# A change to a kernel

A Trainium2 kernel in Tile. Each change is traced through the code before it is run; then its result is given, and at the end why.

## The inputs

From the reference program:

~~~python
D_MODEL = 1024
BATCH = 1
SEQ = 512
DEPTH = 2
GRID_W = 64
CTX_LEN = 256
EPS = 1e-6
N_MOD = 6
ATTN_HEADS = 8
ATTN_KV_HEADS = 2
HEAD_DIM = 64
AXIS_DIM = HEAD_DIM // 2
ROPE_THETA = 10000.0
Q_BLOCK = 128
SSM_HEADS = 8
SSM_HEAD_DIM = 64
SSM_D_INNER = SSM_HEADS * SSM_HEAD_DIM
SSM_GROUPS = 2
SSM_STATE = 64
SSM_CONV_W = 3
SSM_CHUNK = 128
SSM_CONV_DIM = SSM_D_INNER + 2 * SSM_GROUPS * SSM_STATE
Q_DIM = ATTN_HEADS * HEAD_DIM
KV_DIM = ATTN_KV_HEADS * HEAD_DIM
IDX_K = Q_DIM
IDX_V = IDX_K + KV_DIM
IDX_Z = IDX_V + KV_DIM
IDX_XBC = IDX_Z + SSM_D_INNER
IDX_DT = IDX_XBC + SSM_CONV_DIM
IN_PROJ_DIM = IDX_DT + 2 * SSM_HEADS
MIX_OUT_DIM = Q_DIM + SSM_D_INNER
SC_CONV_W = 3
FFN_HIDDEN = -(-(8 * D_MODEL) // (3 * 256)) * 256
N_EVEN = (DEPTH + 1) // 2
N_ODD = DEPTH // 2
kernel_name = "hybrid_gqa_ssd_shortconv_dit_block"
~~~

The reference program's inputs, by name, type and shape:

~~~text
x: float32 [1, 512, 1024]
c: float32 [1, 1024]
ctx: float32 [1, 256, 1024]
c_ctx: float32 [1024]
ada_w: float32 [2, 1024, 6144]
ada_b: float32 [2, 6144]
norm_mix: float32 [2, 1024]
norm_ffn: float32 [2, 1024]
ffn_w_gate: float32 [2, 1024, 2816]
ffn_w_up: float32 [2, 1024, 2816]
ffn_w_down: float32 [2, 2816, 1024]
hy_w_in: float32 [1, 1024, 2064]
hy_q_norm: float32 [1, 64]
hy_k_norm: float32 [1, 64]
hy_conv_w: float32 [1, 3, 768]
hy_conv_b: float32 [1, 768]
hy_dt_bias: float32 [1, 2, 8]
hy_a_log: float32 [1, 2, 8]
hy_d_skip: float32 [1, 8]
hy_ssm_norm: float32 [1, 512]
hy_w_out: float32 [1, 1024, 1024]
sc_w_in: float32 [1, 1024, 3072]
sc_conv_w: float32 [1, 3, 1024]
sc_w_out: float32 [1, 1024, 1024]
final_norm: float32 [1024]
~~~

## The kernel

This version passes the check below. Parts that the changes do not touch are left out, as marked.

~~~python
from contextlib import ExitStack
import numpy as np
import concourse.bass as bass
from concourse import mybir
F32 = mybir.dt.float32
F32R = mybir.dt.float32r
I32 = mybir.dt.int32
AF = mybir.ActivationFunctionType
ALU = mybir.AluOpType
AX = mybir.AxisListType
PSUM = bass.MemoryType.PSUM
P = 128
D = 1024
KC = D // P
T = 512
TC = 256
NF = 22
EPS = 1e-6
CHUNKS = 6
NEG = -1e30
VEC = {}
_at = 0
for _name, _n in (("c", 8), ("c_ctx", 8), ("ada_b", 96), ("norm_mix", 16), ("norm_ffn", 16), ("final", 8),
                  ("conv_w", 18), ("conv_b", 6), ("d_skip", 4), ("ssm_norm", 4), ("sc_conv", 24)):
    VEC[_name] = (_at, _n)
    _at += _n
NVEC = _at
ROW = {"dt_bias": (0, 16), "a_log": (16, 16), "q_norm": (32, 64), "k_norm": (96, 64)}
NROW = 160
CON = {"ident": 0, "tri_le": 128, "tri_ge": 256, "neg_f": 384, "neg_b": 512, "ones": 640, "cos": 768, "sin": 896}
NCON = 1024
class Pair:
    def __init__(self, pool, name, nk, n=T):
        self.n = n
        self.tiles = [pool.tile([P, n // TC, nk, TC], F32R, name=f"{name}_{x}") for x in ("hi", "lo")]
    def at(self, k, e=None):
        return [a[:, :, k, :] if e is None else a[:, e, k, :] for a in self.tiles]
    def tok(self, k, c):
        return [a[:, c // 2, k, (c % 2) * P:(c % 2) * P + P] for a in self.tiles]
def halves(ap):
    return ap.rearrange("p (a b) -> p a b", a=2)
class Block:
    def __init__(self, ctx, tc, t):
        self.ctx, self.tc, self.nc, self.t = ctx, tc, tc.nc, t
        self.queue = []
    def pool(self, name, bufs=1, **kw):
        return self.ctx.enter_context(self.tc.tile_pool(name=name, bufs=bufs, **kw))
    def pump(self, n, queue=None):
        queue = self.queue if queue is None else queue
        while n > 0 and queue:
            try:
                next(queue[0])
                n -= 1
            except StopIteration:
                queue.pop(0)
    def split(self, hi, lo, src):
        nc = self.nc
        nc.scalar.copy(hi, src)
        nc.vector.tensor_tensor(lo, src, hi.bitcast(F32), ALU.subtract)
    def weight(self, src, n):
        nc = self.nc
        st = self.wp.tile([P, 1024], F32, name="wst", tag="wst", bufs=3)
        nc.sync.dma_start(out=st[:, :n], in_=src)
        hi = self.wp.tile([P, 1024], F32R, name="whi", tag="whi", bufs=3)
        lo = self.wp.tile([P, 1024], F32R, name="wlo", tag="wlo", bufs=3)
        self.split(hi[:, :n], lo[:, :n], st[:, :n])
        return hi, lo
    def mm3(self, out, a, b, start, stop):
        nc = self.nc
        nc.tensor.matmul(out, lhsT=a[0], rhs=b[0], start=start, stop=False)
        nc.tensor.matmul(out, lhsT=a[0], rhs=b[1], start=False, stop=False)
        nc.tensor.matmul(out, lhsT=a[1], rhs=b[0], start=False, stop=stop)
    def rsqrt(self, pool, v, n):
        nc = self.nc
        y = pool.tile([P, n], F32, name="rs_y", tag=f"rs_y{n}", bufs=2)
        t = pool.tile([P, n], F32, name="rs_t", tag=f"rs_t{n}", bufs=2)
        h = pool.tile([P, n], F32, name="rs_h", tag=f"rs_h{n}", bufs=2)
        nc.vector.tensor_scalar(h.bitcast(I32), v.bitcast(I32), 1, None, ALU.logical_shift_right)
        nc.vector.tensor_scalar(y.bitcast(I32), h.bitcast(I32), -1, 0x5F3759DF, ALU.mult, ALU.add)
        nc.vector.tensor_scalar(h, v, -0.5, None, ALU.mult)
        for _ in range(3):
            nc.vector.tensor_tensor(t, y, y, ALU.mult)
            nc.vector.tensor_tensor(t, t, h, ALU.mult)
            nc.vector.scalar_tensor_tensor(y, t, 1.5, y, ALU.add, ALU.mult)
        return y
    def vec(self, name, i=0, n=None):
        at, m = VEC[name]
        return self.vecs[:, at + i:at + i + (m - i if n is None else n)]
    def row(self, name):
        at, m = ROW[name]
        return self.rows[:, at:at + m]
    def con(self, name, n=128):
        return self.cons[:, CON[name]:CON[name] + n]
    def setup(self):
        nc, t = self.nc, self.t
        self.cp = self.pool("const")
        self.wp = self.pool("weights")
        self.act = Pair(self.pool("hidden"), "act", KC)
        self.ps = self.pool("ps", space=PSUM)
        cp = self.cp
        self.vecs = cp.tile([P, NVEC], F32, name="vecs")
        self.rows = cp.tile([P, NROW], F32, name="rows")
        self.cons = cp.tile([P, NCON], F32, name="cons")
        nc.scalar.dma_start(out=self.vecs, in_=t["vecs"])
        nc.scalar.dma_start(out=self.cons, in_=t["cons"])
        nc.scalar.dma_start(out=self.rows, in_=t["rows"])
        self.ident = self.con("ident")
        self.ident_r = cp.tile([P, P], F32R, name="ident_r")
        self.neg_r = cp.tile([P, 2, P], F32R, name="neg_r")
        nc.gpsimd.tensor_copy(self.ident_r, self.ident)
        nc.gpsimd.tensor_copy(self.neg_r, self.cons[:, CON["neg_f"]:CON["neg_f"] + 256].rearrange("p (a b) -> p a b", a=2))
        self.sc = cp.tile([P, 2, KC], F32, name="silu_c")
        cc = self.vecs[:, 0:16].rearrange("p (a b) -> p a b", a=2)
        th = cp.tile([P, 2, KC], F32, name="silu_t")
        nc.scalar.activation(th, cc, AF.Tanh, scale=0.5)
        nc.vector.tensor_scalar(th, th, 1.0, 0.5, ALU.add, ALU.mult)
        nc.vector.tensor_tensor(self.sc, th, cc, ALU.mult)
        self.mod = cp.tile([P, 2, 6, KC], F32, name="mod")
        self.cmod = cp.tile([P, 2, KC], F32, name="cmod")
        self.gsc = cp.tile([P, 2, 2, KC], F32, name="gsc")
        self.cgsc = cp.tile([P, KC], F32, name="cgsc")
    def psA(self, shape=(P, 512)):
        return self.ps.tile(list(shape), F32, name="psA", tag="A", bufs=3)
    def psV(self, shape=(P, 512)):
        return self.ps.tile(list(shape), F32, name="psV", tag="V", bufs=1)
    def psS(self):
        return self.ps.tile([P, 1024], F32, name="psS", tag="S", bufs=2)
    def ada_first(self, pool, jobs):
        nc, t = self.nc, self.t
        for n, j in enumerate((0, 2, 1, 3)):
            part, half = j // 2, j % 2
            acc = self.psS()
            for q in range(4):
                w = pool.tile([P, 2, 512], F32, name="adaw", tag="adaw", bufs=8)
                nc.sync.dma_start(out=w, in_=t["ada"][0, j, :, 2 * q:2 * q + 2, :])
                for i in range(2):
                    k = 2 * q + i
                    nc.tensor.matmul(acc[0:2, 0:512], lhsT=self.sc[:, :, k], rhs=w[:, i], start=(k == 0), stop=(k == KC - 1))
            if n < len(jobs):
                jobs[n]()
            r2 = pool.tile([2, 512], F32, name="r2", tag="r2", bufs=2)
            nc.scalar.copy(r2, acc[0:2, 0:512])
            cols = self.psA((P, 4, 2))
            for n in range(4):
                nc.tensor.matmul(cols[:, n, :], lhsT=r2[:, n * P:(n + 1) * P], rhs=self.ident[0:2, 0:2],
                                 start=True, stop=True)
            hs = slice(4 * half, 4 * half + 4)
            b = self.vec("ada_b", 4 * j, 4)
            nc.vector.tensor_tensor(self.mod[:, 0, part, hs], cols[:, :, 0], b, ALU.add)
            nc.vector.tensor_tensor(self.cmod[:, part, hs], cols[:, :, 1], b, ALU.add)
            if part == 1:
                g = self.vec("norm_mix", 4 * half, 4)
                nc.vector.scalar_tensor_tensor(self.gsc[:, 0, 0, hs], self.mod[:, 0, 1, hs], 1.0, g, ALU.add, ALU.mult)
                nc.vector.scalar_tensor_tensor(self.cgsc[:, hs], self.cmod[:, 1, hs], 1.0, g, ALU.add, ALU.mult)
                yield half
    def ada_rest(self, pool, layer, parts, eng):
        nc, t = self.nc, self.t
        for part in parts:
            ps = None
            for j in range(2):
                acc = pool.tile([P, 512], F32, name="ada_acc", tag="ada_acc", bufs=1)
                for k in range(KC):
                    w = pool.tile([P, 512], F32, name="ada_st", tag="ada_st", bufs=3)
                    nc.sync.dma_start(out=w, in_=t["ada"][layer, part * 2 + j, :, k, :])
                    c = self.sc[:, 0, k:k + 1]
                    if k == 0:
                        eng.tensor_scalar(acc, w, c, None, ALU.mult)
                    elif eng is nc.gpsimd:
                        eng.tensor_scalar(w, w, c, None, ALU.mult)
                        eng.tensor_tensor(acc, acc, w, ALU.add)
                    else:
                        eng.scalar_tensor_tensor(acc, w, c, acc, ALU.mult, ALU.add)
                    if k % 2 == 1 and k < KC - 1:
                        yield
                ps = self.psA((P, 4))
                for n in range(4):
                    nc.tensor.matmul(ps[:, n:n + 1], lhsT=acc[:, n * P:(n + 1) * P], rhs=self.con("ones", 1),
                                     start=True, stop=True)
                m = self.mod[:, layer, part, 4 * j:4 * j + 4]
                nc.vector.tensor_tensor(m, ps, self.vec("ada_b", layer * 48 + part * 8 + 4 * j, 4), ALU.add)
                if part in (1, 4):
                    g = self.vec("norm_mix" if part == 1 else "norm_ffn", layer * 8 + 4 * j, 4)
                    nc.vector.scalar_tensor_tensor(self.gsc[:, layer, part // 4, 4 * j:4 * j + 4], m, 1.0, g,
                                                   ALU.add, ALU.mult)
                yield
    def rstd(self, pool, xt, n, mean=1.0 / D, eps=EPS, groups=1):
        nc = self.nc
        nt = n // P
        per = xt.shape[1] // groups
        ss = self.psA((P, groups * nt))
        for g in range(groups):
            acc = None
            for k in range(g * per, g * per + per):
                sq = pool.tile([P, n], F32, name="sq", tag=f"sq{n}", bufs=3)
                nc.scalar.activation(sq, xt[:, k, :], AF.Square)
                if k == g * per + per - 1:
                    break
                if acc is None:
                    acc = sq
                else:
                    nc.gpsimd.tensor_tensor(acc, acc, sq, ALU.add)
            with self.tc.manual_schedule(engines={mybir.EngineType.PE}):
                for i in range(nt):
                    for x in (acc, sq):
                        nc.tensor.matmul(ss[:, g * nt + i:g * nt + i + 1], lhsT=x[:, i * P:(i + 1) * P],
                                         rhs=self.con("ones", 1), start=(x is acc), stop=(x is sq))
        v = pool.tile([P, groups * nt], F32, name="rs_v", tag=f"rs_v{groups * nt}", bufs=2)
        nc.vector.tensor_scalar(v, ss, mean, eps, ALU.mult, ALU.add)
        r = self.rsqrt(pool, v, groups * nt)
        out = []
        for g in range(groups):
            rb = self.psA((P, n))
            for i in range(nt):
                nc.tensor.matmul(rb[:, i * P:(i + 1) * P],
                                 lhsT=r[:, g * nt + i:g * nt + i + 1].broadcast_to([P, P]),
                                 rhs=self.ident, start=True, stop=True)
            out.append(rb)
        return out if groups > 1 else out[0]
    def norm_mod(self, pool, xt, n, gsc, sh, hi, lo):
        nc = self.nc
        rb = self.rstd(pool, xt, n)
        for k in range(KC):
            u = pool.tile([P, n], F32, name="nm_u", tag=f"nm_u{n}", bufs=2)
            nc.vector.tensor_tensor(u, xt[:, k, :], rb, ALU.mult)
            if k % 2:
                nc.vector.tensor_scalar(u, u, gsc[:, k:k + 1], sh[:, k:k + 1], ALU.mult, ALU.add)
            else:
                nc.scalar.activation(u, u, AF.Identity, bias=sh[:, k:k + 1], scale=gsc[:, k:k + 1])
            self.split(hi[:, k, :], lo[:, k, :], u)
    def hybrid(self):
        nc, tc, t = self.nc, self.tc, self.t
        h = self.act
        hcp = tc.tile_pool(name="ctx_h", bufs=1, side="right")
        hp = hcp.__enter__()
        hc = Pair(hp, "hc", KC, TC)
        with tc.tile_pool(name="start", bufs=1) as sp:
            ct = sp.tile([P, KC, TC], F32, name="ctxT")
            xt = sp.tile([P, KC, T], F32, name="xT0")
            def load(a, src):
                for k in range(0, KC, 4):
                    nc.sync.dma_start(out=a[:, k:k + 4], in_=t[src][:, k:k + 4])
            def scale(a, n):
                rb = sp.tile([P, n], F32, name="rb", tag=f"rb{n}")
                nc.scalar.copy(rb, self.rstd(sp, a, n))
                for k in range(KC):
                    nc.gpsimd.tensor_tensor(a[:, k], a[:, k], rb, ALU.mult)
            def first():
                load(ct, "ctxT")
                load(xt, "xT")
                scale(ct, TC)
            for half in self.ada_first(sp, [first, lambda: scale(xt, T)]):
                for k in range(4 * half, 4 * half + 4):
                    for a, g, s, o in ((ct, self.cgsc, self.cmod[:, 0], hc), (xt, self.gsc[:, 0, 0], self.mod[:, 0, 0], h)):
                        nc.vector.tensor_scalar(a[:, k], a[:, k], g[:, k:k + 1], s[:, k:k + 1], ALU.mult, ALU.add)
                        self.split(*o.at(k), halves(a[:, k]) if a is xt else a[:, None, k])
        with tc.tile_pool(name="mix", bufs=1) as mp:
            return self.mixer(mp, h, hc, hcp)
    def mixer(self, mp, h, hc, hcp):
        nc, tc, t = self.nc, self.tc, self.t
        kt = [mp.tile([P, 768], F32R, name=f"kt{g}") for g in range(2)]
        vz = mp.tile([P, CHUNKS, 2, 192], F32, name="vz")
        nc.gpsimd.memset(vz, 0.0)
        dt = mp.tile([P, CHUNKS, 16], F32, name="dt")
        qd = mp.tile([P, 4, 8, 2, 64], F32, name="qd")
        self.xd = {}
        scm = tc.tile_pool(name="ssm", bufs=1)
        sm = scm.__enter__()
        ppm = tc.tile_pool(name="proj", bufs=1, side="right")
        pp = ppm.__enter__()
        ada = [self.ada_rest(pp, 0, (2, 3, 4), nc.vector)]
        kvl = [self.psA() for _ in range(3)] + [self.psV()]
        kvc = self.psS()
        kv = [kvc[:, 0:272], kvc[:, 512:784]] + [p[:, 0:272] for p in kvl]
        for q in range(4):
            w = self.weight(t["w_kvd"][:, 2 * q:2 * q + 2, :], 544)
            wv = [a[:, :544].rearrange("p (a b) -> p a b", a=2) for a in w]
            for i in range(2):
                k = 2 * q + i
                for c in range(CHUNKS):
                    self.mm3(kv[c], hc.tok(k, c) if c < 2 else h.tok(k, c - 2), [wv[0][:, i], wv[1][:, i]], k == 0, k == KC - 1)
            self.pump(1, ada)
        ssk = pp.tile([P, CHUNKS, 2], F32, name="ssk")
        ssq = pp.tile([P, 4, 8], F32, name="ssq")
        kn = pp.tile([P, CHUNKS, 2, 64], F32, name="kn")
        qn = qd[:, :, :, 0, :]
        for c in range(CHUNKS):
            k3 = kv[c][:, 0:128].rearrange("p (a b) -> p a b", a=2)
            sq = pp.tile([P, 2, 64], F32, name="ksq", tag="ksq", bufs=2)
            nc.scalar.activation(sq, k3, AF.Square)
            nc.vector.tensor_reduce(ssk[:, c, :], sq, AX.X, ALU.add)
            nc.scalar.copy(kn[:, c], k3)
            nc.vector.tensor_copy(vz[:, c, :, 64:128], kv[c][:, 128:256].rearrange("p (a b) -> p a b", a=2))
            nc.vector.tensor_tensor(dt[:, c, :], kv[c][:, 256:272], self.row("dt_bias"), ALU.add)
        qs = [self.psS(), self.psS()]
        qp = [qs[i // 2][:, (i % 2) * 512:][:, :512] for i in range(4)]
        for q in range(4):
            w = self.weight(t["w_q"][:, 2 * q:2 * q + 2, :], 1024)
            wv = [a.rearrange("p (a b) -> p a b", a=2) for a in w]
            for i in range(2):
                k = 2 * q + i
                for c in range(4):
                    self.mm3(qp[c], h.tok(k, c), [wv[0][:, i], wv[1][:, i]], k == 0, k == KC - 1)
            self.pump(1, ada)
        for c in range(4):
            q3 = qp[c].rearrange("p (a b) -> p a b", a=8)
            sq = pp.tile([P, 8, 64], F32, name="qsq", tag="qsq", bufs=1)
# ... lines 307 to 310 left out
        xf = sm.tile([P, 4, T], F32, name="xf")
        zf = sm.tile([P, 4, T], F32, name="zf")
        bf = sm.tile([P, T], F32, name="bf")
        cf = sm.tile([P, T], F32, name="cf")
        xtok = sm.tile([P, CHUNKS, T], F32, name="xtok")
        btok = sm.tile([P, CHUNKS, 2, 2, 64], F32, name="btok")
        cw = sm.tile([P, 24], F32, name="half_conv")
        at = VEC["conv_w"][0]
        nc.vector.tensor_scalar(cw, self.vecs[:, at:at + 24], 0.5, None, ALU.mult)
        for j in range(10):
# ... lines 321 to 329 left out
            if j < 6:
# ... lines 331 to 333 left out
                if pc is not None:
                    dc = pp.tile([P, TC], F32, name="ctx_f", tag="ctx_f", bufs=1)
                    self.conv_silu(pp, dc, pc, cw, j, TC)
                    self.to_tok(j, dc, 0, 2, xtok, btok)
            else:
                th = pp.tile([P, T], F32, name="cs_t", tag=f"cs_t{T}", bufs=2)
# ... lines 340 to 348 left out
        scm2 = tc.tile_pool(name="ssm2", bufs=1)
        sm = scm2.__enter__()
        apm = tc.tile_pool(name="attn", bufs=1, side="right")
# ... lines 352 to 354 left out
        for _ in range(3):
# ... lines 356 to 364 left out
    def heads_prep(self, mp, pp, ssk, ssq, kn, qn, kt, qd):
# ... lines 366 to 371 left out
        for nm in ("k_norm", "q_norm"):
            g = self.row(nm)
            tt = pp.tile([P, 4, 4, 32], F32, name=nm + "_tab")
# ... lines 375 to 378 left out
        for c in range(CHUNKS):
            kd = pp.tile([P, 2, 2, 64], F32, name="kd", tag="kd", bufs=2)
# ... lines 381 to 404 left out
    def head_rstd(self, pool, ss, n):
        nc = self.nc
        v = pool.tile([P, n], F32, name=f"hr{n}")
        nc.vector.tensor_scalar(v, ss, 1.0 / 64, EPS, ALU.mult, ALU.add)
        return self.rsqrt(pool, v, n)
    def rope(self, pool, dst, src, tab, nh):
# ... lines 411 to 414 left out
        for i, j in ((0, 1), (2, 3)):
            u = pool.tile([P, nh, 32], F32, name="rp_u", tag=f"rp_u{nh}", bufs=2)
            v = pool.tile([P, nh, 32], F32, name="rp_v", tag=f"rp_v{nh}", bufs=2)
# ... lines 418 to 423 left out
    def conv_silu(self, pool, dst, ps, cw, j, n):
        nc = self.nc
        acc = pool.tile([P, n], F32, name="cs_a", tag=f"cs_a{n}", bufs=2)
        th = pool.tile([P, n], F32, name="cs_t", tag=f"cs_t{n}", bufs=2)
        nc.scalar.activation(acc, ps, AF.Identity, bias=cw[:, 18 + j:19 + j], scale=cw[:, 6 + j:7 + j])
        nc.vector.scalar_tensor_tensor(acc[:, 1:n], ps[:, 0:n - 1], cw[:, j:j + 1], acc[:, 1:n], ALU.mult, ALU.add)
        nc.vector.scalar_tensor_tensor(acc[:, 0:n - 1], ps[:, 1:n], cw[:, 12 + j:13 + j], acc[:, 0:n - 1],
                                       ALU.mult, ALU.add)
        nc.scalar.activation(th, acc, AF.Tanh)
        nc.vector.scalar_tensor_tensor(dst, th, 1.0, acc, ALU.add, ALU.mult)
# ... lines 434 to 446 left out
    def ssd(self, mp, sm, m, dt, xf, zf, bf, cf, xtok, btok):
        nc, tc = self.nc, self.tc
        f96 = lambda n: mp.tile([P, CHUNKS, 16], F32, name=n)
        aneg = mp.tile([P, 16], F32, name="aneg")
# ... lines 451 to 468 left out
        with tc.manual_schedule(engines={mybir.EngineType.PE}):
            nc.tensor.matmul(ap[:, 0, :, 0:8], lhsT=self.con("tri_le"), rhs=dta[:, :, 0:8], start=True, stop=True)
            nc.tensor.matmul(ap[:, 0, :, 8:16], lhsT=self.con("tri_ge"), rhs=dta[:, :, 8:16], start=True, stop=True)
            nc.tensor.matmul(ap[:, 1], lhsT=self.con("ones"), rhs=dta, start=True, stop=True)
# ... lines 473 to 481 left out
        nhi = mp.tile([P, CHUNKS, 16], F32R, name="nhi")
        nlo = mp.tile([P, CHUNKS, 16], F32R, name="nlo")
        self.split(nhi, nlo, nacs)
        cdup = [sm.tile([P, T], F32, name=f"cdup{g}") for g in range(2)]
# ... lines 486 to 488 left out
        hin = [sm.tile([P, 512], F32, name=f"hin{c}") for c in range(4)]
        yield
        spm = tc.tile_pool(name="chunk", bufs=1)
        sp = spm.__enter__()
        hrun = sp.tile([P, 4, P], F32, name="hrun", tag="ce", bufs=2).rearrange("p a b -> p (a b)")
        held = sp.tile([P, 4, P], F32, name="held", tag="ce", bufs=2).rearrange("p a b -> p (a b)")
        def states(c, dirs):
            out = []
            for g in range(2):
                xw = sp.tile([P, 2, 4, 64], F32, name="xw", tag="xw", bufs=2)
# ... lines 499 to 525 left out
        for g, e, ps in st0:
# ... lines 527 to 553 left out
        with tc.tile_pool(name="gate", bufs=1) as sp:
# ... lines 555 to 557 left out
            for j in range(4):
                u = sp.tile([P, T], F32, name="yu", tag="yu", bufs=2)
# ... lines 560 to 562 left out
    def ssd_unit(self, sp, c, g, dt, acs, nhi, nlo, ea, bf, cf, cdup, hin, xtok, xf, y):
# ... lines 564 to 567 left out
        cbs = sp.tile([P, P], F32, name="cbs", tag="cbs", bufs=2)
# ... lines 569 to 571 left out
        ed = sp.tile([P, 4, 2, 64], F32, name="ed", tag="ed", bufs=1)
# ... lines 573 to 587 left out
        lx = sp.tile([P, 2, 4, P], F32, name="lx", tag="lx", bufs=2)
# ... lines 589 to 600 left out
        ce = sp.tile([P, 4, P], F32, name="ce", tag="ce", bufs=2)
# ... lines 602 to 613 left out
    def attn_queries(self, ap, qd, hf, pr):
        nc = self.nc
        tp = self.psA((P, 2, 2, P))
        for hh in range(2):
            for i in range(2):
                nc.tensor.transpose(out=tp[:, hh, i], in_=qd[:, 2 * hf + i, 2 * pr + hh].rearrange("p a b -> p (a b)"),
                                    identity=self.ident)
        qh = [ap.tile([P, 2, 2, P], F32R, name=n, tag=n, bufs=2) for n in ("q_hi", "q_lo")]
        self.split(qh[0], qh[1], tp)
        return qh
    def attn_scores(self, ap, qh, kt, hh):
        nc, tc = self.nc, self.tc
        out = []
        for i in range(2):
            s = self.psS()
            with tc.manual_schedule(engines={mybir.EngineType.PE}):
                for c0, n in ((0, 512), (512, 256)):
                    for x in range(2):
                        nc.tensor.matmul(s[:, c0:c0 + n], lhsT=qh[x][:, hh, i], rhs=kt[:, c0:c0 + n],
                                         start=(x == 0), stop=(x == 1))
            sv = s[:, 0:768]
            mx = ap.tile([P, 1], F32, name="mx", tag="mx", bufs=4)
            nc.vector.tensor_reduce(mx, sv, AX.X, ALU.max)
            nc.vector.tensor_scalar(mx, mx, -0.125, None, ALU.mult)
            e = ap.tile([P, 768], F32, name="ex", tag="ex", bufs=4)
            sm = ap.tile([P, 1], F32, name="sm", tag="sm", bufs=4)
            nc.scalar.activation(e, sv, AF.Exp, bias=mx, scale=0.125, accum_out=sm)
            nc.vector.reciprocal(sm, sm)
            nc.vector.tensor_scalar(e, e, sm, None, ALU.mult)
            out.append(e)
        return out
    def attn_values(self, ap, ps, vz, av, hh):
        nc = self.nc
        vs = slice(64, 192) if hh == 0 else slice(0, 128)
        for c in range(0, CHUNKS, 2):
            tp = self.psA((P, 2, 2, P))
            for a in range(2):
                for i in range(2):
                    nc.tensor.transpose(out=tp[:, a, i], in_=ps[i][:, (c + a) * P:(c + a + 1) * P], identity=self.ident)
            pt = ap.tile([P, 2, 2, P], F32, name="pt", tag="pt", bufs=3)
            (nc.vector.tensor_copy if c == 2 else nc.scalar.copy)(pt, tp)
            for a in range(2):
                kc = c + a + 2 if c < 4 else c + a - 4
                nc.tensor.matmul(av, lhsT=vz[:, kc, vs], rhs=pt[:, a], start=(hh == 0 and c + a == 0),
                                 stop=(hh == 1 and c + a == CHUNKS - 1))
    def attention(self, ap, m, qd, kt, vz):
        heads = [(hf, pr, hh) for hf in range(2) for pr in range(4) for hh in range(2)]
        qh, ps, av = {}, {}, {}
        def scores(n):
            hf, pr, hh = heads[n]
            if hh == 0:
                qh[n // 2] = self.attn_queries(ap, qd, hf, pr)
            ps[n] = self.attn_scores(ap, qh[n // 2], kt[pr // 2], hh)
        scores(0)
        yield
        for n, (hf, pr, hh) in enumerate(heads):
            if n + 1 < len(heads):
                scores(n + 1)
            if hh == 0:
                av = self.psV((P, 2, P))
            self.attn_values(ap, ps.pop(n), vz[:, :, pr // 2], av, hh)
            if hh == 1:
                self.split(*m.at(pr, hf), av.rearrange("p a b -> p (a b)"))
            yield
    def project(self, xt, src, m, gate, between, nk=KC, order=None, tail=1):
        nc = self.nc
        order = list(range(nk)) if order is None else order
        def load(d):
            out = {}
            for k0 in range(0, nk, KC):
                n = min(KC, nk - k0)
                w = self.weight(src[d][:, k0:k0 + n, :], n * P)
                for k in range(n):
                    out[k0 + k] = [a[:, k * P:(k + 1) * P] for a in w]
            return out
        def accumulate(d, w, e=None):
            ts = slice(0, T) if e is None else slice(TC * e, TC * e + TC)
            ps = self.psA()[:, ts]
            for k in order:
                self.mm3(ps, w[k], m.at(k, e), k == order[0], k == order[-1])
            nc.vector.scalar_tensor_tensor(xt[:, d, ts], ps, gate[:, d:d + 1], xt[:, d, ts], ALU.mult, ALU.add)
        for d in range(KC - tail):
            accumulate(d, load(d))
            self.pump(3)
        ws = [load(d) for d in range(KC - tail, KC)]
        for e in range(2):
            for i, d in enumerate(range(KC - tail, KC)):
                accumulate(d, ws[i], e)
            between(e)
    def entry(self, xt, i, j):
        def run(e):
            ts = slice(TC * e, TC * e + TC)
            h = [a[:, e] for a in self.act.tiles]
            self.norm_mod(self.np, xt[:, :, ts], TC, self.gsc[:, i, j, :], self.mod[:, i, 3 * j, :], *h)
        return run
    def ffn(self, i, xt, after, bg=None):
        nc, tc, t = self.nc, self.tc, self.t
        with tc.tile_pool(name=f"ffn{i}", bufs=1) as fp:
            hid = Pair(fp, "ffn_h", NF)
            if bg is not None:
                self.queue.append(bg(fp))
            def up(gu, w, e):
                for x in range(2):
                    out = gu[:, x] if e is None else gu[:, x, TC * e:TC * e + TC]
                    for k in range(KC):
                        self.mm3(out, [a[:, k * P:(k + 1) * P] for a in w[x]], self.act.at(k, e), k == 0, k == KC - 1)
            for f in range(NF):
                gu = self.psS().rearrange("p (a b) -> p a b", a=2)
                w = [self.weight(t["w_gu"][i, f, x], 1024) for x in range(2)]
                for e in (0, 1) if f == 0 else (None,):
                    up(gu, w, e)
                sg = fp.tile([P, T], F32, name="sg", tag="sg", bufs=2)
                nc.scalar.activation(sg, gu[:, 0], AF.Silu)
                nc.vector.tensor_tensor(sg, sg, gu[:, 1], ALU.mult)
                self.split(*hid.at(f), halves(sg))
                self.pump(2)
            self.project(xt, t["w_dn"][i], hid, self.mod[:, i, 5, :], after, NF)
            self.pump(1000)
    def shortconv(self, xt, after):
        nc, tc, t = self.nc, self.tc, self.t
        with tc.tile_pool(name="sconv", bufs=1) as fp:
            m = Pair(fp, "sconv_h", KC)
            for j in range(KC):
                ps = [self.psA() for _ in range(3)]
                ws = [self.weight(t["w_sc"][j, x], 1024) for x in (1, 2, 0)]
                for e in (0, 1) if j == 0 else (None,):
                    for p, w in zip(ps, ws):
                        out = p if e is None else p[:, TC * e:TC * e + TC]
                        for k in range(KC):
                            self.mm3(out, [a[:, k * P:(k + 1) * P] for a in w], self.act.at(k, e), k == 0, k == KC - 1)
                gc = fp.tile([P, T], F32, name="sc_g", tag="sc_g", bufs=2)
                nc.scalar.copy(gc, ps[0])
                nc.vector.tensor_tensor(gc, gc, ps[1], ALU.mult)
                acc = fp.tile([P, T], F32, name="sc_a", tag="sc_a", bufs=2)
                w = [self.vec("sc_conv", 8 * q + j, 1) for q in range(3)]
                nc.scalar.activation(acc, gc, AF.Copy, scale=w[1])
                nc.vector.scalar_tensor_tensor(acc[:, 1:T], gc[:, 0:T - 1], w[0], acc[:, 1:T], ALU.mult, ALU.add)
                nc.vector.scalar_tensor_tensor(acc[:, 0:T - 1], gc[:, 1:T], w[2], acc[:, 0:T - 1], ALU.mult, ALU.add)
                nc.vector.tensor_tensor(acc, acc, ps[2], ALU.mult)
                self.split(*m.at(j), halves(acc))
            self.project(xt, t["w_so"], m, self.mod[:, 1, 2, :], after, tail=3)
    def run(self):
        nc, tc, t = self.nc, self.tc, self.t
        self.setup()
        m = self.hybrid()
        with tc.tile_pool(name="xres", bufs=1) as xp:
            xt = xp.tile([P, KC, T], F32, name="xT")
            self.np = xp
            for k in range(KC):
                nc.sync.dma_start(out=xt[:, k], in_=t["xT"][:, k])
            self.project(xt, t["w_o"], m, self.mod[:, 0, 2, :], self.entry(xt, 0, 1), order=(4, 5, 6, 7, 0, 1, 2, 3),
                         tail=3)
            def late(fp):
                yield from self.ada_rest(fp, 0, (5,), nc.vector)
                yield from self.ada_rest(fp, 1, range(6), nc.vector)
            def final(e):
                ts = slice(TC * e, TC * e + TC)
                rb = self.rstd(xp, xt[:, :, ts], TC)
                for k in range(KC):
                    a = xt[:, k, ts]
                    nc.vector.scalar_tensor_tensor(a, a, self.vec("final", k, 1), rb, ALU.mult, ALU.mult)
                    if k % 4 == 3:
                        nc.sync.dma_start(out=t["out"][:, k - 3:k + 1, ts], in_=xt[:, k - 3:k + 1, ts])
            self.ffn(0, xt, self.entry(xt, 1, 0), late)
            self.shortconv(xt, self.entry(xt, 1, 1))
            self.ffn(1, xt, final)
def _cols(v):
    v = np.asarray(v).reshape(-1)
    return v.reshape(-1, P).T
def _tiles(w, n):
    k, m = w.shape
    return w.reshape(k // P, P, m // n, n).transpose(2, 1, 0, 3)
def _layout(i):
    f = {k: np.asarray(v) for k, v in i.items()}
    even = np.concatenate([np.arange(0, 64, 2), np.arange(1, 64, 2)])
    hp = lambda n: np.concatenate([h * 64 + even for h in range(n)])
    w = f["hy_w_in"][0]
    a = {}
    a["xT"] = f["x"][0].T.reshape(KC, P, T).transpose(1, 0, 2)
    a["ctxT"] = f["ctx"][0].T.reshape(KC, P, TC).transpose(1, 0, 2)
    kv = np.concatenate([w[:, 512:640][:, hp(2)], w[:, 640:768], w[:, 2048:2064]], axis=1)
    a["w_kvd"] = kv.reshape(KC, P, 272).transpose(1, 0, 2)
    a["w_q"] = w[:, :512][:, hp(8)].reshape(KC, P, 512).transpose(1, 0, 2)
    a["w_f"] = _tiles(np.concatenate([w[:, 1280:2048], w[:, 768:1280]], axis=1), P)
    a["w_o"] = _tiles(f["hy_w_out"][0], P)
    a["w_gu"] = np.stack([np.stack([_tiles(f["ffn_w_gate"][l], P), _tiles(f["ffn_w_up"][l], P)], axis=1)
                          for l in range(2)])
    a["w_dn"] = np.stack([_tiles(f["ffn_w_down"][l], P) for l in range(2)])
    s = f["sc_w_in"][0]
    a["w_sc"] = np.stack([_tiles(s[:, q * D:(q + 1) * D], P) for q in range(3)], axis=1)
    a["w_so"] = _tiles(f["sc_w_out"][0], P)
    a["ada"] = np.stack([_tiles(f["ada_w"][l], 512) for l in range(2)])
    parts = [_cols(f["c"]), _cols(f["c_ctx"]), _cols(f["ada_b"]), _cols(f["norm_mix"]), _cols(f["norm_ffn"]),
             _cols(f["final_norm"]), _cols(f["hy_conv_w"][0]), _cols(f["hy_conv_b"]),
             _cols(np.repeat(f["hy_d_skip"][0], 64)), _cols(f["hy_ssm_norm"]), _cols(f["sc_conv_w"][0])]
    a["vecs"] = np.concatenate(parts, axis=1)
    r = np.concatenate([f["hy_dt_bias"][0].reshape(-1), f["hy_a_log"][0].reshape(-1), f["hy_q_norm"][0][even],
                        f["hy_k_norm"][0][even]])
    a["rows"] = np.broadcast_to(r[None], (P, NROW))
    con = np.zeros((P, NCON), np.float32)
    q = np.arange(P)
    le = q[:, None] <= q[None, :]
    ge = q[:, None] >= q[None, :]
    con[:, 0:128] = np.eye(P)
    con[:, 128:256] = le
    con[:, 256:384] = ge
    con[:, 384:512] = np.where(le, 0.0, NEG)
    con[:, 512:640] = np.where(ge, 0.0, NEG)
    con[:, 640:768] = 1.0
    tok = np.arange(T)
    inv = (1.0 / (np.float32(10000.0) ** (np.arange(0, 32, 2, dtype=np.float32) / np.float32(32)))).astype(np.float32)
    ang = np.concatenate([(tok // 64).astype(np.float32)[:, None] * inv, (tok % 64).astype(np.float32)[:, None] * inv],
                         axis=1)
    con[:, 768:896] = np.cos(ang).reshape(4, P, 32).transpose(1, 0, 2).reshape(P, 128)
    con[:, 896:1024] = np.sin(ang).reshape(4, P, 32).transpose(1, 0, 2).reshape(P, 128)
    a["cons"] = con
    return {k: np.ascontiguousarray(v) for k, v in a.items()}
def kernel(**inputs):
    import concourse.bacc as _bacc
    import concourse.tile as _tile
    from concourse.bass_utils import run_bass_kernel_spmd as _run
    arrays = _layout(inputs)
    nc = _bacc.Bacc("TRN2", target_bir_lowering=False, num_devices=1)
    t = {k: nc.dram_tensor(k, v.shape, mybir.dt.from_np(v.dtype), kind="ExternalInput").ap() for k, v in arrays.items()}
    t["out"] = nc.dram_tensor("out", (P, KC, T), F32, kind="ExternalOutput").ap()
    with _tile.TileContext(nc) as tc:
        with ExitStack() as ctx:
            Block(ctx, tc, t).run()
    r = _run(nc, [arrays], core_ids=[0])
    o = r.results[0]["out"]
    return np.ascontiguousarray(o.transpose(2, 1, 0).reshape(1, T, D))
~~~

## The check

Each version is built for the chip and then run in the instruction-level simulator with its race detector on. The run must end, and the outputs must be finite and agree with the reference within bounds. A version can fail by a data race, a semaphore race, a deadlock, NaN or inf, wrong values, a read of memory that it has not written, or a refusal by the build. The simulator fills memory that was never written with NaN and refuses most reads of bytes that still belong to an earlier tile. Tile gives a tile its slot at its first write; tiles of one tag take their slots in the order in which the code first writes them, while other ready work may be reordered; a deadlock over slots is found when the kernel is built.

## Change 1, to the kernel above

~~~diff
--- before.py
+++ after.py
@@ -43,6 +43,7 @@
     def __init__(self, ctx, tc, t):
         self.ctx, self.tc, self.nc, self.t = ctx, tc, tc.nc, t
         self.queue = []
+        self.due = []
     def pool(self, name, bufs=1, **kw):
         return self.ctx.enter_context(self.tc.tile_pool(name=name, bufs=bufs, **kw))
     def pump(self, n, queue=None):
@@ -70,6 +71,23 @@
         nc.tensor.matmul(out, lhsT=a[0], rhs=b[0], start=start, stop=False)
         nc.tensor.matmul(out, lhsT=a[0], rhs=b[1], start=False, stop=False)
         nc.tensor.matmul(out, lhsT=a[1], rhs=b[0], start=False, stop=stop)
+        if self.due:
+            self.tick(3 * int(np.prod(out.shape[1:])))
+    def tick(self, cols):
+        while self.due:
+            job, left = self.due[0]
+            if left > cols:
+                self.due[0] = (job, left - cols)
+                return
+            cols -= left
+            wait = next(job, None)
+            if wait is None:
+                self.due.pop(0)
+            else:
+                self.due[0] = (job, wait)
+    def flush(self, n=0):
+        while len(self.due) > n:
+            self.tick(1 << 30)
     def rsqrt(self, pool, v, n):
         nc = self.nc
         y = pool.tile([P, n], F32, name="rs_y", tag=f"rs_y{n}", bufs=2)
@@ -204,29 +222,45 @@
                     for x in (acc, sq):
                         nc.tensor.matmul(ss[:, g * nt + i:g * nt + i + 1], lhsT=x[:, i * P:(i + 1) * P],
                                          rhs=self.con("ones", 1), start=(x is acc), stop=(x is sq))
+        out = self.spread(pool, ss, nt, mean, eps, groups)
+        return out if groups > 1 else out[0]
+    def spread(self, pool, ss, nt, mean, eps, groups):
+        nc = self.nc
         v = pool.tile([P, groups * nt], F32, name="rs_v", tag=f"rs_v{groups * nt}", bufs=2)
         nc.vector.tensor_scalar(v, ss, mean, eps, ALU.mult, ALU.add)
         r = self.rsqrt(pool, v, groups * nt)
         out = []
         for g in range(groups):
-            rb = self.psA((P, n))
+            rb = self.psA((P, nt * P))
             for i in range(nt):
                 nc.tensor.matmul(rb[:, i * P:(i + 1) * P],
                                  lhsT=r[:, g * nt + i:g * nt + i + 1].broadcast_to([P, P]),
                                  rhs=self.ident, start=True, stop=True)
             out.append(rb)
-        return out if groups > 1 else out[0]
-    def norm_mod(self, pool, xt, n, gsc, sh, hi, lo):
-        nc = self.nc
-        rb = self.rstd(pool, xt, n)
-        for k in range(KC):
-            u = pool.tile([P, n], F32, name="nm_u", tag=f"nm_u{n}", bufs=2)
-            nc.vector.tensor_tensor(u, xt[:, k, :], rb, ALU.mult)
-            if k % 2:
-                nc.vector.tensor_scalar(u, u, gsc[:, k:k + 1], sh[:, k:k + 1], ALU.mult, ALU.add)
-            else:
-                nc.scalar.activation(u, u, AF.Identity, bias=sh[:, k:k + 1], scale=gsc[:, k:k + 1])
-            self.split(hi[:, k, :], lo[:, k, :], u)
+        return out
+    def square(self, xt, d, e):
+        nc, pool = self.nc, self.np
+        ts = slice(0, T) if e is None else slice(TC * e, TC * e + TC)
+        n = ts.stop - ts.start
+        if d == 0:
+            self.acc = pool.tile([P, T], F32, name="sq_acc", tag="sq_acc", bufs=1)
+            nc.scalar.activation(self.acc, xt[:, 0], AF.Square)
+            return
+        sq = pool.tile([P, n], F32, name="sq", tag=f"sq{n}", bufs=2)
+        nc.scalar.activation(sq, xt[:, d, ts], AF.Square)
+        if d == KC - 1:
+            return [self.acc[:, ts], sq]
+        nc.gpsimd.tensor_tensor(self.acc[:, ts], self.acc[:, ts], sq, ALU.add)
+    def renorm(self, terms, use):
+        nc = self.nc
+        yield 3500
+        ss = self.psA((P, 2))
+        for i in range(2):
+            for x in terms:
+                nc.tensor.matmul(ss[:, i:i + 1], lhsT=x[:, i * P:(i + 1) * P], rhs=self.con("ones", 1),
+                                 start=(x is terms[0]), stop=(x is terms[1]))
+        yield 8500
+        use(self.spread(self.np, ss, 2, 1.0 / D, EPS, 1)[0])
     def hybrid(self):
         nc, tc, t = self.nc, self.tc, self.t
         h = self.act
@@ -692,19 +726,31 @@
             for k in order:
                 self.mm3(ps, w[k], m.at(k, e), k == order[0], k == order[-1])
             nc.vector.scalar_tensor_tensor(xt[:, d, ts], ps, gate[:, d:d + 1], xt[:, d, ts], ALU.mult, ALU.add)
+            return self.square(xt, d, e)
         for d in range(KC - tail):
             accumulate(d, load(d))
             self.pump(3)
         ws = [load(d) for d in range(KC - tail, KC)]
         for e in range(2):
             for i, d in enumerate(range(KC - tail, KC)):
-                accumulate(d, ws[i], e)
-            between(e)
+                terms = accumulate(d, ws[i], e)
+            job = self.renorm(terms, lambda rb, e=e: between(e, rb))
+            self.due.append((job, next(job)))
     def entry(self, xt, i, j):
-        def run(e):
+        nc = self.nc
+        gsc, sh = self.gsc[:, i, j, :], self.mod[:, i, 3 * j, :]
+        def run(e, rb):
             ts = slice(TC * e, TC * e + TC)
-            h = [a[:, e] for a in self.act.tiles]
-            self.norm_mod(self.np, xt[:, :, ts], TC, self.gsc[:, i, j, :], self.mod[:, i, 3 * j, :], *h)
+            for k in range(KC):
+                u = self.np.tile([P, TC], F32, name="nm_u", tag="nm_u", bufs=3)
+                nc.vector.tensor_tensor(u, xt[:, k, ts], rb, ALU.mult)
+                if k % 2:
+                    nc.vector.tensor_scalar(u, u, gsc[:, k:k + 1], sh[:, k:k + 1], ALU.mult, ALU.add)
+                else:
+                    nc.scalar.activation(u, u, AF.Identity, bias=sh[:, k:k + 1], scale=gsc[:, k:k + 1])
+                hi, lo = self.act.at(k, e)
+                nc.scalar.copy(hi, u)
+                (nc.vector, nc.gpsimd)[k % 2].tensor_tensor(lo, u, hi.bitcast(F32), ALU.subtract)
         return run
     def ffn(self, i, xt, after, bg=None):
         nc, tc, t = self.nc, self.tc, self.t
@@ -717,30 +763,43 @@
                     out = gu[:, x] if e is None else gu[:, x, TC * e:TC * e + TC]
                     for k in range(KC):
                         self.mm3(out, [a[:, k * P:(k + 1) * P] for a in w[x]], self.act.at(k, e), k == 0, k == KC - 1)
-            for f in range(NF):
-                gu = self.psS().rearrange("p (a b) -> p a b", a=2)
-                w = [self.weight(t["w_gu"][i, f, x], 1024) for x in range(2)]
-                for e in (0, 1) if f == 0 else (None,):
-                    up(gu, w, e)
+            def finish(f, gu):
                 sg = fp.tile([P, T], F32, name="sg", tag="sg", bufs=2)
                 nc.scalar.activation(sg, gu[:, 0], AF.Silu)
                 nc.vector.tensor_tensor(sg, sg, gu[:, 1], ALU.mult)
                 self.split(*hid.at(f), halves(sg))
                 self.pump(2)
+            def start(f):
+                return (self.psS().rearrange("p (a b) -> p a b", a=2),
+                        [self.weight(t["w_gu"][i, f, x], 1024) for x in range(2)])
+            first = [start(0), start(1)]
+            self.flush(1)
+            for e in range(2):
+                for gu, w in first:
+                    up(gu, w, e)
+                self.flush()
+            for f, (gu, w) in enumerate(first):
+                finish(f, gu)
+            for f in range(2, NF):
+                gu, w = start(f)
+                up(gu, w, None)
+                finish(f, gu)
             self.project(xt, t["w_dn"][i], hid, self.mod[:, i, 5, :], after, NF)
             self.pump(1000)
     def shortconv(self, xt, after):
         nc, tc, t = self.nc, self.tc, self.t
         with tc.tile_pool(name="sconv", bufs=1) as fp:
             m = Pair(fp, "sconv_h", KC)
+            self.flush(1)
             for j in range(KC):
-                ps = [self.psA() for _ in range(3)]
+                ps = [self.psA() for _ in range(2)] + [self.psS()[:, 0:512]]
                 ws = [self.weight(t["w_sc"][j, x], 1024) for x in (1, 2, 0)]
                 for e in (0, 1) if j == 0 else (None,):
                     for p, w in zip(ps, ws):
                         out = p if e is None else p[:, TC * e:TC * e + TC]
                         for k in range(KC):
                             self.mm3(out, [a[:, k * P:(k + 1) * P] for a in w], self.act.at(k, e), k == 0, k == KC - 1)
+                    self.flush()
                 gc = fp.tile([P, T], F32, name="sc_g", tag="sc_g", bufs=2)
                 nc.scalar.copy(gc, ps[0])
                 nc.vector.tensor_tensor(gc, gc, ps[1], ALU.mult)
@@ -756,19 +815,19 @@
         nc, tc, t = self.nc, self.tc, self.t
         self.setup()
         m = self.hybrid()
-        with tc.tile_pool(name="xres", bufs=1) as xp:
+        with tc.tile_pool(name="xres", bufs=1) as xp, ExitStack() as es:
             xt = xp.tile([P, KC, T], F32, name="xT")
             self.np = xp
             for k in range(KC):
                 nc.sync.dma_start(out=xt[:, k], in_=t["xT"][:, k])
+            es.enter_context(tc.manual_schedule(engines={mybir.EngineType.PE}))
             self.project(xt, t["w_o"], m, self.mod[:, 0, 2, :], self.entry(xt, 0, 1), order=(4, 5, 6, 7, 0, 1, 2, 3),
                          tail=3)
             def late(fp):
                 yield from self.ada_rest(fp, 0, (5,), nc.vector)
                 yield from self.ada_rest(fp, 1, range(6), nc.vector)
-            def final(e):
+            def final(e, rb):
                 ts = slice(TC * e, TC * e + TC)
-                rb = self.rstd(xp, xt[:, :, ts], TC)
                 for k in range(KC):
                     a = xt[:, k, ts]
                     nc.vector.scalar_tensor_tensor(a, a, self.vec("final", k, 1), rb, ALU.mult, ALU.mult)
@@ -777,6 +836,7 @@
             self.ffn(0, xt, self.entry(xt, 1, 0), late)
             self.shortconv(xt, self.entry(xt, 1, 1))
             self.ffn(1, xt, final)
+            self.flush()
 def _cols(v):
     v = np.asarray(v).reshape(-1)
     return v.reshape(-1, P).T
~~~

### Trace

**Step 1. Hunks in order.**
- `__init__`: adds the list `self.due`.
- `mm3`: after its three matmuls it calls `self.tick(3 * columns)`. `tick` and `flush` step generators at trace time.
- `rstd`: its tail moves into `spread`, with `rb` as `psA((P, nt * P))`. `norm_mod` goes.
- `square`: new tags `sq_acc` (bufs 1), `sq512` and `sq256` (bufs 2) in `self.np`.
- `renorm`: a generator holding `ss` and `rb`, both in PSUM tag A.
- `project`: `accumulate` returns `self.square(...)`; each half queues a job.
- `entry`: `run(e, rb)`, with tag `nm_u` (bufs 3) and the odd `lo` subtractions on GpSimd.
- `ffn`: f=0 and f=1 are started together, with the halves outside and f inside.
- `shortconv`: the third accumulator moves to tag S; flushes are added.
- `run`: PE is under `manual_schedule` for everything from the first `project`; a last `flush` is added.

**Step 2. Does a job run twice or re-enter itself?** `self.due.append((job, next(job)))` runs the generator only to `yield 3500`. After 3500 columns `tick` emits the `ss` matmuls and gets 8500; after that `use` runs, `next(job, None)` gives None and the job is popped. Inside a job the matmuls are `nc.tensor.matmul`, not `mm3`, so `tick` is not entered from itself. `flush(1)` with two jobs left would finish both, since `tick(1 << 30)` runs on through the list. This would only be early, not wrong.

**Step 3. When does job 0 finish?** In the first `project`, tail=3: half e=1 has 3 × 8 = 24 calls of `mm3`, each 3 × 256 = 768 columns, in all 18432. Job 0 needs 3500 + 8500 = 12000, so it ends there. In the FFN, tail=1 and nk=22 give 22 × 768 = 16896, also enough. Job 1 is thus the only one left at `self.flush(1)`.

**Step 4. The square terms.** For d=0, `self.acc` is written over all 512 columns; d=1..6 add to it on GpSimd from SBUF, which is legal; d=7 returns `[self.acc[:, ts], sq]`. d=0 is always in the undivided loop, because tail is at most 3, so both halves of `acc` have a writer. Can a kept `sq` block the two `sq256` slots? For tail=3, e=0 writes three. The d=7 tile is read by the `ss` matmuls, emitted at the fifth `mm3` of e=1 (5 × 768 = 3840), before the e=1 squares are emitted. The slot comes free.

**Step 5. PSUM tag A with PE in program order.** In `shortconv`, j=0: `ps[0]` and `ps[1]` hold two of three slots, and `ss` then `rb` follow each other through the third. `ss` is released by the VectorE read into `v`, which needs no later PE work; `rb` is released by the eight `tensor_tensor` of `run`. During `project`, one `ps` with `ss` or `rb` is at most a few live tiles, each freed by VectorE or ScalarE. Tag S has two slots, and `first` takes both with its two `gu`; their readers in `finish` come after all their matmuls. No loop appears in PSUM here.

**Step 6. Are the halves of `act` written before they are read?** In `ffn`, e=0 reads `self.act.at(k, 0)`, written by job 0, already emitted. Job 1 is emitted by ticks or by `self.flush()` after the e=0 passes and before the e=1 passes. `shortconv` has the same `self.flush()` inside its e loop. Both halves have their writer first.

**Step 7. How many weight tiles does the new `ffn` start keep alive?** `first = [start(0), start(1)]`, and each `start` makes `[self.weight(...) for x in range(2)]`. That is four calls: W0 (f=0, gate), W1 (f=0, up), W2 (f=1, gate), W3 (f=1, up). Each takes one slot of each of the tags in `weight`:
`hi = self.wp.tile([P, 1024], F32R, name="whi", tag="whi", bufs=3)`, and `wlo` likewise with `bufs=3`. No hunk touches `weight`, so there are three slots.

The readers, in code order:
- e=0: `up` for f=0 reads W0, W1; `up` for f=1 reads W2, W3.
- e=1: `up` for f=0 reads W0, W1 again; then W2, W3.

Slots: W0, W1 and W2 take the three `whi` slots once older weights are done. W3's first write is the `nc.scalar.copy(hi, src)` of `split`, and it needs a released slot. W0 is released only after its last reader, the f=0 matmuls of e=1. W1 and W2 too are read again in e=1.

**Step 8. Can PE run those e=1 matmuls before W3 exists?** Their data allow it: f=0, e=1 needs W0, W1 and `act` half 1. A free PE order might take them first. But `run` now has
`es.enter_context(tc.manual_schedule(engines={mybir.EngineType.PE}))`
around all of this, so PE keeps the order in which the code writes its instructions, as its earlier uses around matmul groups suggest. On PE the f=1, x=1, e=0 matmuls, which read W3, stand before the f=0, e=1 matmuls. The Trainium skill page on TensorE also has matmuls start and complete in program order, so the chip itself would not overtake either.

The cycle: W3's copy waits for a `whi` slot; the earliest releaser, W0, waits for its e=1 matmuls; these stand on PE behind the e=0 matmuls of f=1; those wait for W3. No other instruction breaks it, since ticks only add PE work and `self.flush()` between halves adds `ss` and `rb`. `wlo` repeats the cycle.

**Step 9. Do the other places fit three?** `project` with tail=3 and nk=8 loads three weights; tail=1 with nk=22 makes loads for k0=0, 8, 16, also three. `shortconv` holds three per j. Only the new FFN start exceeds the count. In the replaced loop, two weights at f=0 were reused over e, so three slots were enough.

**Step 10. Space and operands.** SBUF grows by `sq_acc` (2 KiB) and `sq512` (4 KiB) in `xres`, while `sq256` loses 1 KiB and `nm_u` gains 1 KiB. The total cannot be formed because parts are left out, but the FFN phase's tiles visible here (`hid` 88 KiB, weights 36 KiB, `act` 32 KiB, `xt` 16 KiB and smaller ones) show no clear overflow. GpSimd operands are all in SBUF.

**Step 11. Weighing.** Deciding code such as `ssd` and `ssd_unit` is partly left out, but it lies before the changed region. The one fault found is the four-weights-in-three-slots cycle at the first `ffn`, certain as long as the PE order is kept as written. The forecast is that the build finds a deadlock over the `whi`/`wlo` slots before any value is computed.

Verdict before the run: it deadlocks (chance of passing: 5 in 100).

### Result

The version deadlocked.

~~~text
DeadlockException: Deadlock detected!
Tile ada_st_4274 (needed by I-4275, InstDMACopy from kernel.py::182) is waiting for a slot of tag 'ada_st' (without tag= or offset=, a tile's tag is its name) of pool 'ffn0' (bufs=3); all of that tag's slots are held by ada_st_4265, ada_st_4268, ada_st_4271.
Tile ada_acc_4264 (needed by I-4267, InstTensorScalarPtr from kernel.py::185) is waiting for a slot of tag 'ada_acc' (without tag= or offset=, a tile's tag is its name) of pool 'ffn0' (bufs=1); all of that tag's slots are held by ada_acc_4162.
Tile whi_3896 (needed by I-3898, InstTensorCopy from kernel.py::59) is waiting for a slot of tag 'whi' (without tag= or offset=, a tile's tag is its name) of pool 'weights' (bufs=3); all of that tag's slots are held by whi_3877, whi_3883, whi_3890.
Tile wst_4278 (needed by I-4279, InstDMACopy from kernel.py::64) is waiting for a slot of tag 'wst' (without tag= or offset=, a tile's tag is its name) of pool 'weights' (bufs=3); all of that tag's slots are held by wst_3894, wst_4199, wst_4205.
If the tiles on a line above must be live at the same time, raise bufs= for their tag or give some of them another tag.
  line 899, in kernel: with _tile.TileContext(nc) as tc:
~~~

## Trying a fix

Steps 7 and 8 found it: `whi_3877`, `whi_3883` and `whi_3890` are W0 to W2, and `whi_3896` is W3. `wst_3894` is W3's staging tile; the `ada_st` and `ada_acc` lines are likely consequences. At most three split weights may span both halves; a fourth slot would need scarce SBUF.

~~~diff
--- before.py
+++ after.py
@@ -759,6 +759,6 @@
             if bg is not None:
                 self.queue.append(bg(fp))
-            def up(gu, w, e):
-                for x in range(2):
+            def up(gu, w, e, xs=(0, 1)):
+                for x in xs:
                     out = gu[:, x] if e is None else gu[:, x, TC * e:TC * e + TC]
                     for k in range(KC):
@@ -770,15 +770,18 @@
                 self.split(*hid.at(f), halves(sg))
                 self.pump(2)
-            def start(f):
+            def start(f, n=2):
                 return (self.psS().rearrange("p (a b) -> p a b", a=2),
-                        [self.weight(t["w_gu"][i, f, x], 1024) for x in range(2)])
-            first = [start(0), start(1)]
+                        [self.weight(t["w_gu"][i, f, x], 1024) for x in range(n)])
+            first = [start(0), start(1, 1)]
             self.flush(1)
             for e in range(2):
                 for gu, w in first:
-                    up(gu, w, e)
+                    up(gu, w, e, range(len(w)))
                 self.flush()
-            for f, (gu, w) in enumerate(first):
-                finish(f, gu)
+            finish(0, first[0][0])
+            gu, w = first[1]
+            w.append(self.weight(t["w_gu"][i, 1, 1], 1024))
+            up(gu, w, None, (1,))
+            finish(1, gu)
             for f in range(2, NF):
                 gu, w = start(f)
~~~

W0, W1 and W2 fill three slots across both halves; W3 is then loaded after W0's last reader and used undivided. Three e=0 passes give 3 × 8 × 768 = 18432 columns, above the 12000 of job 1. Both PSUM slots of tag S stay in use as before. The visible FFN tiles total about 203 KiB, so SBUF is tight but unchanged. A later fault hidden by this deadlock remains the main risk. Chance of passing: 85 in 100.

The patched version passed the check.

The run confirms that the patch cures the fault for the check; the patched version was not run on a chip. The edits of the patch were tested only together. Given up is one of the four half passes before half 1: the up weight of f=1 now runs undivided after both halves. That a fourth slot would not fit was not tried. The printed code shows no other place that keeps more than three weights live.

## Why change 1 failed

The rule that decides the case: weights that must be live together may not exceed the `bufs` of their tag. It comes from the code, and the message states it.

Before the change, the loop over `f` stood outside the loop over `e`. Only the two weights of f=0 had to last over both halves, and they had their last readers before the weights of f=1 were needed.

That `manual_schedule` over PE holds the written order is likely; the message does not name it.

On a chip. The build stops while the instructions are being ordered, so no program exists and nothing reaches a chip.

The trace in hindsight. The forecast was right; the count of step 7 with the PE order of step 8 decided it.

Step 1 is wrong to list `sq256` as a new tag: `rstd` already used it in the same pool with `bufs=3`, as step 10 implies.

Step 8 has two false clauses. One is that the flush between the halves adds `ss` and `rb`: the 32 `mm3` calls of the first half count 24576 columns, more than the 12000 that job 1 needs, so ticks have finished it and that flush finds nothing. The other is "ticks only add PE work". `tick` also resumes `renorm`, which runs `spread` and `use`: VectorE, ScalarE and GpSimd work. None of it releases a weight slot, so the cycle stands.

The claim that `wlo` repeats the cycle is not shown separately: its subtraction reads `hi`, which was never written for the fourth weight. The patched version leaves the ticks, squares and tag use of steps 2 to 6 in place, which settles those doubts for the check.

To carry over. When a change makes loaded tiles last longer, as by putting a loop over halves outside a loop over them, count the tiles of one tag that must be live together against its `bufs`, in the order in which the engine runs their readers.
